# A change to a kernel

A Trainium2 kernel in Tile. Each change is traced through the code before it is run; then its result is given, and at the end why.

## The inputs

From the reference program:

~~~python
D_MODEL = 1024
BATCH = 1
SEQ = 1024
DEPTH = 1
DEC_BATCH = 8
DEC_SEQ = 4
PAST_LEN = 4096
PAGE_SIZE = 128
ATTN_WIDTH = D_MODEL // 2
HEAD_DIM = 64
N_HEADS = ATTN_WIDTH // HEAD_DIM
N_KV_HEADS = 2
GROUP = N_HEADS // N_KV_HEADS
KV_WIDTH = N_KV_HEADS * HEAD_DIM
WINDOW = 128
POOL_WIDTH = D_MODEL - ATTN_WIDTH
POOL_WINDOWS = (2, 4, 8, 16)
N_POOL_GROUPS = len(POOL_WINDOWS)
POOL_GROUP_WIDTH = POOL_WIDTH // N_POOL_GROUPS
POOL_STATE = max(POOL_WINDOWS) - 1
IN_WIDTH = ATTN_WIDTH + 2 * KV_WIDTH + POOL_WIDTH
MIX_WIDTH = ATTN_WIDTH + POOL_WIDTH
D_FF = ((8 * D_MODEL + 3 * 256 - 1) // (3 * 256)) * 256
PLE_DIM = 256
EPS = 1e-6
kernel_name = "hymba_pool_swa_sink_decoder_step"
_drawn_inputs = setup_inputs
def setup_inputs(seed: int = 0) -> dict:
    key = jax.random.key(seed)
    ks = jax.random.split(key, 24)
    f32 = jnp.float32
    def nrm(k, shape, scale):
        return jax.random.normal(k, shape, f32) * scale
    def gain(k, shape):
        return 1.0 + 0.1 * jax.random.normal(k, shape, f32)
    return {
        "x_prompt": nrm(ks[0], (BATCH, SEQ, D_MODEL), 1.0),
        "x_sample": nrm(ks[1], (DEC_BATCH, DEC_SEQ, D_MODEL), 1.0),
        "p_prompt": nrm(ks[2], (DEPTH, BATCH, SEQ, PLE_DIM), 1.0),
        "p_sample": nrm(ks[3], (DEPTH, DEC_BATCH, DEC_SEQ, PLE_DIM), 1.0),
        "cache_k": nrm(ks[4], (DEPTH, DEC_BATCH, WINDOW, N_KV_HEADS, HEAD_DIM), 1.0),
        "cache_v": nrm(ks[5], (DEPTH, DEC_BATCH, WINDOW, N_KV_HEADS, HEAD_DIM), 1.0),
        "state_pool": nrm(ks[6], (DEPTH, DEC_BATCH, POOL_STATE, POOL_WIDTH), 1.0),
        "norm_mix_pre": gain(ks[7], (DEPTH, D_MODEL)),
        "norm_mix_post": gain(ks[8], (DEPTH, D_MODEL)),
        "norm_ffn_pre": gain(ks[9], (DEPTH, D_MODEL)),
        "norm_ffn_post": gain(ks[10], (DEPTH, D_MODEL)),
        "w_in": nrm(ks[11], (DEPTH, D_MODEL, IN_WIDTH), D_MODEL ** -0.5),
        "w_out": nrm(ks[12], (DEPTH, MIX_WIDTH, D_MODEL), MIX_WIDTH ** -0.5),
        "attn_sinks": nrm(ks[13], (DEPTH, N_HEADS), 0.5),
        "w_pool": nrm(ks[14], (DEPTH, N_POOL_GROUPS, POOL_GROUP_WIDTH, POOL_GROUP_WIDTH), POOL_GROUP_WIDTH ** -0.5),
        "pool_scale": gain(ks[15], (DEPTH, POOL_WIDTH)),
        "w_gate": nrm(ks[16], (DEPTH, D_MODEL, D_FF), D_MODEL ** -0.5),
        "w_up": nrm(ks[17], (DEPTH, D_MODEL, D_FF), D_MODEL ** -0.5),
        "w_down": nrm(ks[18], (DEPTH, D_FF, D_MODEL), D_FF ** -0.5),
        "w_ple": nrm(ks[19], (DEPTH, PLE_DIM, D_MODEL), PLE_DIM ** -0.5),
        "w_ple_gate": nrm(ks[20], (DEPTH, D_MODEL, D_MODEL), D_MODEL ** -0.5),
    }
def setup_inputs(seed=0):
    import zlib
    import numpy as np
    out = dict(_drawn_inputs(seed))
    spreads = {}
    factors = {'attn_sinks': 8.0}
    for name, (base, spread) in spreads.items():
        noise = np.random.default_rng([zlib.crc32(name.encode()), seed]).standard_normal(out[name].shape)
        drawn = base * np.exp(spread * noise) if base else spread * noise
        out[name] = __import__('jax').numpy.asarray(drawn.astype(out[name].dtype))
    for name, factor in factors.items():
        out[name] = (out[name] * factor).astype(out[name].dtype)
    return out
~~~

## The kernel

This version passes the check below. Parts that the changes do not touch are left out, as marked.

~~~python
from contextlib import ExitStack
import numpy as np
import concourse.bass as bass
import concourse.tile as tile
from concourse import mybir
from concourse._compat import with_exitstack
from concourse.masks import make_identity
F32 = mybir.dt.float32
F32R = mybir.dt.float32r
AF = mybir.ActivationFunctionType
ALU = mybir.AluOpType
AX = mybir.AxisListType
P = 128
D = 1024
KC = D // P
SEQ = 1024
NDEC, DSEQ = 8, 4
T = SEQ + NDEC * DSEQ
G = 3
N = T // G
NS = (N,) * G
OFF = tuple(N * g for g in range(G + 1))
NX = N
TB = 3
WIN = 128
NB = SEQ // WIN
PW = (2, 4, 8, 16)
PST = 15
FFC = 22
REST = 2
PLE_DIRECT = 4
LEFT = FFC - 1
TRIPLES = 2 * LEFT // 3
W_LOOK = 6
BLOCKS = 9
DECODE = (
    (2, "C02", "P5", "-", "P2"),
    (1, "v15", "P1", "-", "P2"),
    (0, "v19", "P0", "+", "v15"),
    (0, "v28", "v15", "+", "P3"),
    (0, "C10", "v19", "+", "P3"),
# ... lines 42 to 51 left out
    (12, "v18", "v17", "-", "P9"),
    (13, "C21", "P13", "-", "v18"),
    (13, "C20", "v30", "-", "C21"),
    (14, "C11", "v18", "-", "P14"),
)
COPIED = (1, 5, 9, 11)
PRODUCTS = {"first": (0, 1, 2, 3, 4, 5, 9), "last": (6, 7, 8, 10, 11, 12, 13, 14)}
KEPT = ("C00", "P5", "P9")
EARLY_EMBED = 2
SIDE = (0, 1, 2)
PLE = 256
EPS = 1e-6
NEG = -1.0e30
UPRE = 16
UEXT = PST + DSEQ
ULEN = UPRE + SEQ + NDEC * UEXT
W_PAIRS = 4
W_RAW = 3
WARM = 9
A_SLOTS = 28
@with_exitstack
def trunk_kernel(
    ctx: ExitStack,
    tc: tile.TileContext,
    x,
    p,
# ... lines 78 to 85 left out
    w_pg,
    w_ple,
    gains,
    pscale,
# ... lines 90 to 105 left out
):
    nc = tc.nc
    te, ve, se, ge = nc.tensor, nc.vector, nc.scalar, nc.gpsimd
    cpool = ctx.enter_context(tc.tile_pool(name="cpool", bufs=1))
    apool = ctx.enter_context(tc.tile_pool(name="apool", bufs=1))
    top = ctx.enter_context(ExitStack())
    def open_pool(name, bufs=1):
        return top.enter_context(tc.tile_pool(name=name, bufs=bufs, reuse_waits="tile"))
    wpool, spool, fpool = open_pool("wpool"), open_pool("spool", 2), open_pool("fpool")
    psum = ctx.enter_context(tc.tile_pool(name="psum", bufs=8, space=bass.MemoryType.PSUM))
    dpool = ctx.enter_context(tc.tile_pool(name="dpool", bufs=1, space=bass.MemoryType.DRAM))
    cnt = [0]
    def nm(s):
        cnt[0] += 1
        return f"{s}{cnt[0]}"
    def act_tile(shape, dt=F32, s="a"):
        return apool.tile(shape, dt, tag="a", bufs=A_SLOTS, name=nm(s))
    def half(g, dt=F32, s="h"):
        return act_tile([P, 4, NS[g]], dt, s)
    pinned = [False]
    def mt(out, src):
        ins = te.transpose(out, src, ident)
        if pinned[0]:
            tc.keep_in_program_order(ins)
    def mm(*args, **kw):
        ins = te.matmul(*args, **kw)
        if pinned[0]:
            tc.keep_in_program_order(ins)
    def bank():
        return psum.tile([P, 512], F32, tag="b", name=nm("b"))
    def tmp(n, s="t", dt=F32):
        return spool.tile([P, n], dt, tag="tmp", bufs=tmps[0], name=nm(s), padded_shape=[P, NX])
    tmps = [6]
    def const(shape, src=None, s="c", dt=F32, pool=None):
        t = (pool or cpool).tile(shape, dt, name=nm(s))
        if src is not None:
            nc.scalar.dma_start(t, src)
        return t
# ... lines 144 to 163 left out
    def fix(ins):
        if fixed[0]:
            tc.keep_in_program_order(ins)
    def split(hi, lo, src, eng=ve):
        fix(se.copy(hi, src))
        fix(eng.tensor_tensor(lo, src, hi.bitcast(F32), op=ALU.subtract))
    raws, pairs = {}, {}
    def w_load(j):
        if j >= limit[0] or j in raws:
            return
        src, shape = plan[j]
        t = wpool.tile(shape, F32, tag="wr", bufs=W_RAW, name=nm("wr"))
        nc.sync.dma_start(t, src)
        raws[j] = t
    def w_tile(shape, s):
        return wpool.tile(shape, F32R, tag="wp", bufs=2 * W_PAIRS, name=nm(s))
    def w_split(j):
        if j >= limit[0] or j in pairs:
            return
        w_load(j)
        shape = plan[j][1]
        hi, lo = w_tile(shape, "wh"), w_tile(shape, "wl")
        split(hi, lo, raws[j])
        pairs[j] = (hi, lo)
    lazy = [False]
    def weights(j, ahead=W_PAIRS - 1):
        for i in range(j, j + (0 if lazy[0] else ahead) + 1):
            w_split(i)
            w_load(i + 1)
        return pairs[j]
    def add_plan(src, shape):
        plan.append((src, shape))
        return len(plan) - 1
    U0 = [add_plan(w_in[6 + c], [P, KC, P]) for c in range(4)]
    WK = add_plan(w_in[0], [P, KC, P])
    WV = add_plan(w_in[1], [P, KC, P])
    WQ = [add_plan(w_in[2 + c], [P, KC, P]) for c in range(4)]
    WOP = [add_plan(w_out_a[1, j], [P, 4, 256]) for j in range(2)]
    WOA, WO = [[], [], []], [[None] * 4, [None] * 4]
# ... lines 203 to 209 left out
    def gemm(ps, ops, start=True, stop=True):
        last = len(ops) - 1
        for i, (wh, wl, xh, xl) in enumerate(ops):
            mm(ps, wh, xh, start=start and i == 0, stop=False)
            mm(ps, wh, xl, start=False, stop=False)
            mm(ps, wl, xh, start=False, stop=stop and i == last)
    def ops8(w, xs):
        wh, wl = w
        return [
            (wh[:, k, :], wl[:, k, :], xs[k // 4][0][:, k % 4, :], xs[k // 4][1][:, k % 4, :])
            for k in range(KC)
        ]
    def rstd_first(acc):
# ... lines 223 to 227 left out
        sd = spool.tile([P, TB], F32, tag="sd", name=nm("sd"))
        fix(se.activation(sd, sm[:, :TB], AF.Sqrt, bias=epst, scale=1.0 / D))
        fix(ve.reciprocal(sd, sd))
        hl = spool.tile([P, 2, TB], F32R, tag="hl", name=nm("hl"))
# ... lines 232 to 248 left out
    def rstd_steps(acc, wait=14, keep=lambda ins: ins):
        w = acc.shape[1] // 4
        sm = bank()
        for j in range(4):
            mm(sm[32 * j : 32 * j + 32, :w], ones[:, :32], acc[:, j * w : (j + 1) * w], start=True, stop=True)
        t = act_tile([P, 2 * (TB * P + w)], F32R, "dg")
        dgs = [t[:, h * TB * P : h * TB * P + 4 * w] for h in range(2)]
        hl = t[:, 2 * TB * P :].rearrange("p (h k) -> p h k", h=2)
        sd = cpool.tile([P, w], F32, tag="sw", bufs=2, name=nm("sw"))
        keep(se.activation(sd, sm[:, :w], AF.Sqrt, bias=epst, scale=1.0 / D))
        keep(ve.reciprocal(sd, sd))
        keep(ve.tensor_copy(hl[:, 0], sd))
        keep(ve.tensor_tensor(hl[:, 1], sd, hl[:, 0].bitcast(F32), op=ALU.subtract))
        for h in range(2):
            part = hl[:, h].bitcast(F32).unsqueeze(1).to_broadcast([P, 4, w])
            leads = lead.unsqueeze(2).to_broadcast([P, 4, w])
            keep(ve.tensor_tensor(dgs[h].rearrange("p (i k) -> p i k", i=4), leads, part, op=ALU.mult))
        yield 6, wait
        ps = bank()
        for h in range(2):
            mm(ps[:, : 4 * w], ones_r, dgs[h], start=h == 0, stop=h == 1)
        return ps[:, : 4 * w]
    def acc_rows():
        t = act_tile([P, 4, NX], s="acc")
        return [t[:, g, : NS[g]] for g in range(G)]
    def sum_halves(sqs, acc, eng=ve):
        a, b = sqs
        fix(eng.tensor_tensor(a, a, b, op=ALU.add))
        fix(eng.tensor_tensor(a[:, 0:2, :], a[:, 0:2, :], a[:, 2:4, :], op=ALU.add))
        fix(eng.tensor_tensor(acc, a[:, 0, :], a[:, 1, :], op=ALU.add))
    def bc4(r):
        return r.unsqueeze(1).to_broadcast([P, 4, r.shape[1]])
    def load(dst, src):
        tc.keep_in_program_order(nc.sync.dma_start(dst, src))
    tc.keep_in_program_order(se.activation(const([P, 1]), epst, AF.Sqrt))
    warm = bank()
    for _ in range(WARM):
        te.matmul(warm[:, :P], ones, ones, start=True, stop=True)
    xr = {}
    def x_load(g, h, n=1):
        xr[g, h] = half(g, s="xr")
        for c in range(0, 4, 4 // n):
            cs = slice(c, c + 4 // n)
            k = slice(4 * h + c, 4 * h + c + 4 // n)
            load(xr[g, h][:, cs, :], x[:, k, OFF[g] : OFF[g + 1]])
    xs, acc1, r1 = [[None] * 2 for _ in range(G)], acc_rows(), [None] * G
    def x_low(g, h, *cs):
        hi, lo = xs[g][h]
        for c in cs:
            gc = gn[:, 0, 4 * h + c : 4 * h + c + 1]
            fix(
                ve.scalar_tensor_tensor(
                    lo[:, c, :], xr[g, h][:, c, :], gc, hi[:, c, :].bitcast(F32), op0=ALU.mult, op1=ALU.subtract
                )
            )
    def x_operand(g, h, lows=4):
        xs[g][h] = half(g, F32R), half(g, F32R)
        for c in range(4):
            gc = gn[:, 0, 4 * h + c : 4 * h + c + 1]
            fix(se.activation(xs[g][h][0][:, c, :], xr[g, h][:, c, :], AF.Identity, scale=gc))
            if c < lows:
                x_low(g, h, c)
    def x_squares(g, *hs):
        for h in hs:
            fix(se.activation(xr[g, h], xr[g, h], AF.Square))
    def x_sums(g):
        sum_halves([xr[g, h] for h in range(2)], acc1[g])
    def u_load(c, h):
        j = U0[c]
        if h == 0:
            shape = plan[j][1]
            raws[j] = act_tile(shape) if c == 3 else wpool.tile(shape, F32, tag="wr", bufs=W_RAW, name=nm("wr"))
        load(raws[j][:, 4 * h : 4 * h + 4, :], plan[j][0][:, 4 * h : 4 * h + 4, :])
    def u_split(c, h):
        j = U0[c]
        if h == 0:
            pairs[j] = w_tile(plan[j][1], "wh"), w_tile(plan[j][1], "wl")
        split(*(t[:, 4 * h : 4 * h + 4, :] for t in pairs[j]), raws[j][:, 4 * h : 4 * h + 4, :])
# ... lines 327 to 356 left out
        load(dst, src)
    wpl = wpool.tile([P, 4, P], F32, tag="wr", bufs=W_RAW, name="wpl")
    nc.sync.dma_start(wpl, w_pool)
    mixp, mixa = [None] * G, [None] * G
    def mix_tiles(g):
        return half(g, F32R, "mh"), half(g, F32R, "ml")
    wpl2 = fpool.tile([P, 2, 4, P], F32R, name=nm("wpl"))
    wplh, wpll = wpl2[:, 0], wpl2[:, 1]
    sts = fpool.tile([P, 8 * NDEC * PST + 4 * 16 + 4 * PST], F32, name=nm("sts"))
    n = 4 * NDEC * PST
    stt, pso = (sts[:, i * n : (i + 1) * n].rearrange("p (c b t) -> p c b t", c=4, t=PST) for i in range(2))
    pfx = sts[:, 2 * n : 2 * n + 64].rearrange("p (c t) -> p c t", c=4)
    ppo = sts[:, 2 * n + 64 :].rearrange("p (c t) -> p c t", c=4)
    nc.scalar.dma_start(pfx, pfix)
    nc.sync.dma_start(stt, st)
    def toks(a, g):
        lo, hi = UPRE + OFF[g], UPRE + min(SEQ, OFF[g + 1])
        parts = [(a[:, lo:hi], slice(0, hi - lo))]
        if hi - lo < NS[g]:
            d = a[:, UPRE + SEQ : ULEN].rearrange("p (b t) -> p b t", t=UEXT)
            parts.append((d[:, :, PST:], slice(hi - lo, NS[g])))
        return parts
    def like(a, v):
        return a.rearrange("p (b t) -> p b t", t=DSEQ) if len(v.shape) == 3 else a
    us, ups = [], {}
    for c in range(4):
        ue = act_tile([P, ULEN])
        ge.memset(ue[:, 0:UPRE], 0.0)
        us.append(ue)
    def u_decode(c):
        return us[c][:, UPRE + SEQ : ULEN].rearrange("p (b t) -> p b t", t=UEXT)
    def u_prod(c, g, h):
        if h == 0:
            ups[c, g] = bank()
        ps = ups[c, g][:, : NS[g]]
        wh, wl = pairs[U0[c]]
        xh, xl = xs[g][h]
        second, third = [(wh, xl), (wl, xh)][:: -1 if (c, g, h) == (0, 0, 0) else 1]
        for k in range(4):
            mm(ps, wh[:, 4 * h + k, :], xh[:, k, :], start=h == 0 and k == 0, stop=False)
            mm(ps, second[0][:, 4 * h + k, :], second[1][:, k, :], start=False, stop=False)
        for k in range(4):
            mm(ps, third[0][:, 4 * h + k, :], third[1][:, k, :], start=False, stop=h == 1 and k == 3)
    def u_evict(c, g):
        for v, cols in toks(us[c], g):
            fix(ve.tensor_tensor(v, like(ups[c, g][:, cols], v), like(r1[g][:, cols], v), op=ALU.mult))
    def u_norm(steps, g):
        try:
            next(steps)
        except StopIteration as e:
            fix(se.copy(acc1[g], e.value))
            r1[g] = acc1[g]
# ... lines 409 to 474 left out
    def u_mix(c):
        for g in range(G):
            ps = bank()
            hi, lo = mixp[g][0][:, c, :], mixp[g][1][:, c, :]
            gemm(ps[:, : NS[g]], [(wplh[:, c, :], wpll[:, c, :], hi, lo)])
            gc = psc[:, c : c + 1]
            se.activation(hi, ps[:, : NS[g]], AF.Identity, scale=gc)
            ve.scalar_tensor_tensor(lo, ps[:, : NS[g]], gc, hi.bitcast(F32), op0=ALU.mult, op1=ALU.subtract)
    qkv = []
    def project(i, j, g):
        ps = bank()
        gemm(ps[:, : NS[g]], ops8(weights(j), xs[g]))
        ve.tensor_tensor(qkv[i][:, OFF[g] : OFF[g + 1]], ps[:, : NS[g]], r1[g], op=ALU.mult)
    PROJ = [WK, WV, *WQ]
# ... lines 489 to 541 left out
    def softmax(*parts):
        scale = 0.125
        held = []
        for t, nh, sk, nsk in parts:
            mx = spool.tile([P, nh], F32, tag="mx", name=nm("mx"))
            fix(ve.tensor_reduce(mx, t, axis=AX.X, op=ALU.max))
            nmx = spool.tile([P, nh], F32, tag="nmx", name=nm("nmx"))
            fix(ve.scalar_tensor_tensor(nmx, mx, -scale, nsk, op0=ALU.mult, op1=ALU.min))
            es = spool.tile([P, nh], F32, tag="es", name=nm("es"))
# ... lines 551 to 553 left out
        for (t, nh, _, _), (nmx, es) in zip(parts, held):
            se.activation(es, es, AF.Exp)
            sm = spool.tile([P, nh], F32, tag="sm", name=nm("sm"))
# ... lines 557 to 561 left out
        for (t, nh, _, _), (_, es), sm in zip(parts, held, sums):
# ... lines 563 to 566 left out
    def m4(i):
        return am[:, i, :].unsqueeze(1).to_broadcast([P, 4, WIN])
    def v4(a):
        return a.rearrange("p (c k) -> p c k", k=WIN)
# ... lines 571 to 573 left out
        lo = b * WIN + WIN - nk
# ... lines 575 to 605 left out
    def weigh(t):
        for kv in range(2):
            hs = slice(4 * kv, 4 * kv + 4)
            softmax((t[:, hs, :], 4, skp[:, hs], nskp[:, hs]))
    def turned(b, t):
        ptc = act_tile([P, 8, WIN])
        ptp = act_tile([P, 8, WIN]) if b else None
        for kv in range(2):
            ps = bank()
            hs = slice(4 * kv, 4 * kv + 4)
            for c in range(4):
                mt(ps[:, c * P : (c + 1) * P], t[:, 4 * kv + c, :])
            fix(ve.tensor_tensor(ptc[:, hs, :], v4(ps), m4(2), op=ALU.mult))
            if b:
                fix(ve.tensor_tensor(ptp[:, hs, :], v4(ps), m4(3), op=ALU.mult))
        return ptc, ptp
# ... lines 622 to 642 left out
    NK = 2 * WIN + NDEC * DSEQ
# ... lines 644 to 656 left out
        for rows, ps in sides:
# ... lines 658 to 662 left out
    def dturned(t):
        pt = act_tile([P, 6, P])
        n = NDEC * DSEQ
        ps, pn = bank(), bank()
        for i in range(4):
            mt(ps[:, i * P : (i + 1) * P], t[:, i // 2, i % 2 * P : (i % 2 + 1) * P])
        for kv in range(2):
            mt(pn[:n, kv * P : (kv + 1) * P], t[:, kv, 2 * WIN :])
        se.copy(pt[:, 0:4, :], ps.rearrange("p (b c) -> p b c", c=P))
        se.copy(pt[:n, 4:6, :], pn[:n, : 2 * P].rearrange("p (b c) -> p b c", c=P))
        return pt
# ... lines 674 to 694 left out
    def out_pool(m, g):
        wh, wl = weights(WOP[m // 2], 1)
        cols = slice((m % 2) * P, (m % 2 + 1) * P)
        ps = bank()
        hi, lo = mixp[g]
        gemm(ps[:, : NS[g]], [(wh[:, k, cols], wl[:, k, cols], hi[:, k, :], lo[:, k, :]) for k in range(4)])
        se.copy(ys[g][0][:, m, :], ps[:, : NS[g]])
    acc = acc_rows()
    def squares_into(acc_g, src, first, eng=ve):
        if first:
            se.activation(acc_g, src, AF.Square)
        else:
            sq = tmp(src.shape[-1], "sq")
            se.activation(sq, src, AF.Square)
            eng.tensor_tensor(acc_g, acc_g, sq, op=ALU.add)
    def out_attn(m, g):
        wh, wl = weights(WOA[(g + 1) % 3][m // 2], 1)
        cols = slice((m % 2) * P, (m % 2 + 1) * P)
        ps = bank()
        hi, lo = mixa[g]
        gemm(ps[:, : NS[g]], [(wh[:, k, cols], wl[:, k, cols], hi[:, k, :], lo[:, k, :]) for k in range(4)])
        yv = ys[g][0][:, m, :]
        ve.tensor_tensor(yv, yv, ps[:, : NS[g]], op=ALU.add)
        squares_into(acc[g], yv, m == 0 and g != 1)
        se.activation(yv, yv, AF.Identity, scale=gn[:, 1, m : m + 1])
    def out_proj(m, g):
        w = weights(WO[g != 2][m], int(g == 2 and m < KC - 1))
        ps = bank()
        if ys[g][1] is None:
            ys[g][1] = half(g, s="y")
        ops = ops8(w, [mixa[g], mixp[g]])
        gemm(ps[:, : NS[g]], ops[:4], stop=False)
        if g != 2:
            turn(12)
        gemm(ps[:, : NS[g]], ops[4:], start=False)
        se.activation(ys[g][1][:, m - 4, :], ps[:, : NS[g]], AF.Identity, scale=gn[:, 1, m : m + 1])
        squares_into(acc[g], ps[:, : NS[g]], (m, g) == (4, 1))
# ... lines 732 to 736 left out
    def filler(n):
        for _ in range(n):
            if fill:
                f, *at = fill.pop(0)
                f(*at)
    order = [6, 7, 5, 0, 1, 2, 3, 4]
# ... lines 743 to 781 left out
    x1d = [[dpool.tile([P, 4, NS[g]], F32, name=nm("x1d")) for _ in range(2)] for g in range(G)]
# ... lines 783 to 785 left out
    def busy(n):
        dve[0] = max(dve[0], now[0]) + n
    def turn(n):
        now[0] += n
        for ch in sorted([ch for ch in chains if ch[2]] or chains, key=lambda ch: ch[3]):
            while ch in chains and max(ch[1], dve[0] if ch[3] else 0) <= now[0]:
                try:
                    load, wait = next(ch[0])
                except StopIteration:
                    chains.remove(ch)
                    break
                busy(load)
                ch[1] = dve[0] + wait
    def chain(steps, wait=0, alone=False, low=0):
        chains.append([steps, now[0] + wait, alone, low])
    def finish():
        while chains:
            ch = min(chains, key=lambda ch: ch[3])
            if next(ch[0], ch) is ch:
                chains.remove(ch)
    def until(ready):
        while not ready():
            ch = min(chains, key=lambda ch: ch[3])
            if next(ch[0], ch) is ch:
                chains.remove(ch)
    def flat(t):
        return t[0][0], t[0][1], t[1][0], t[1][1]
    def f_operand(src, g, eng=ve):
        hi, lo = half(g, F32R, "fh"), half(g, F32R, "fl")
        split(hi, lo, src, eng)
        return hi, lo
    def plus(out, a, b, eng=ve):
        eng.tensor_tensor(out, a, b, op=ALU.add)
    def minus(out, a, b, eng=ve):
        eng.tensor_tensor(out, a, b, op=ALU.subtract)
    HB = {}
    V = {}
    def f_parts(g):
        f0, f1 = ys[g]
# ... lines 825 to 837 left out
        (f0, f1), _, (f02, f12) = ys
# ... lines 839 to 841 left out
        HB[2] = f_operand(V["d"], 0)
# ... lines 843 to 845 left out
        HB[1] = f_operand(V["d"], 0)
# ... lines 847 to 849 left out
        HB[0] = f_operand(V["d"], 0)
# ... lines 851 to 854 left out
        HB[9] = f_operand(s9, 0)
        yield 10, 0
    def sums_last():
        while 9 not in HB:
            yield 0, 6
        (s, u), (f0, f1), (f02, f12) = ys
# ... lines 861 to 864 left out
        x = half(0, s="vx")
        minus(x, u, s)
        yield 10, 0
        HB[6] = f_operand(x, 0)
        yield 10, 0
        x = half(0, s="vx")
        plus(x, s, f12)
        yield 10, 0
        HB[7] = f_operand(x, 0)
        yield 10, 0
        plus(f12, u, f12)
        yield 10, 0
        HB[8] = f_operand(f12, 0)
        yield 10, 0
        minus(f0, f1, f0)
        yield 10, 0
        HB[10] = f_operand(s, 0)
        yield 10, 0
        plus(f02, s, f02)
        yield 10, 0
        HB[11] = f_operand(f02, 0)
        yield 10, 0
        plus(f02, f02, f0)
        yield 10, 0
        while not kept:
            yield 0, 6
        HB[12] = f_operand(f02, 0)
        yield 10, 0
        HB[14] = f_operand(f0, 0)
        yield 10, 0
    def ffn_steps(g):
        r = yield from rstd_steps(acc[g])
        for yh, xh in zip(ys[g], x1[g]):
            ve.tensor_tensor(yh, yh, bc4(r), op=ALU.mult)
            plus(xh, xh, yh)
            se.activation(yh, xh, AF.Square)
            yield 20, 0
        yield 0, 13
        sum_halves(ys[g], acc[g])
        yield 20, 6
        r = yield from rstd_steps(acc[g])
        for h in range(2):
            nc.sync.dma_start(x1d[g][h], x1[g][h])
            for c in range(4):
                k = 4 * h + c
                ve.scalar_tensor_tensor(
                    ys[g][h][:, c, :], x1[g][h][:, c, :], gn[:, 2, k : k + 1], r, op0=ALU.mult, op1=ALU.mult
                )
            yield 14, 0
        yield from f_parts(g)
    ed = [[dpool.tile([P, 4, N], F32, name=nm("ed")) for _ in range(2)] for g in range(G)]
    hid_d = [[dpool.tile([P, min(4, FFC - c), N], F32, name=nm("hd")) for c in range(0, FFC, 4)] for g in range(G)]
    pls = [None] * G
    praw = [None] * G
    def pl_split():
        for g in (2, 0, 1):
            split(*pls[g], praw[g], ge)
    def pl_load():
        for g in (2, 0, 1):
            pl = half(g, F32R, "pl")
            pls[g] = pl[:, 0:2, :], pl[:, 2:4, :]
            praw[g] = act_tile([P, 2, NS[g]])
            nc.sync.dma_start(praw[g], p[:, :, OFF[g] : OFF[g + 1]])
    pinned[0] = True
    chain(ffn_steps(2), 8, low=1)
    for g in (0, 1):
        for kind in ("attn", "proj")[:: 1 - 2 * g]:
            if (kind, g) == ("proj", 0):
                for m in range(4, KC):
                    weights(WO[1][m], 0)
                    busy(7.5)
            for m in range(4):
                if kind == "attn":
                    out_attn(m, g)
                    busy(5.5 + 7.5 * (m % 2))
# ... lines 940 to 942 left out
                turn(12)
        chain(ffn_steps(g), 14, low=2 * g)
        if g == 0:
            pl_load()
            pl_split()
    top.close()
    bpool, spool, wpool = open_pool("bpool"), open_pool("spool1", 2), open_pool("wpool1")
    tmps[0] = 11
    LOADS, WALK, made = [], [], [0]
    def walk(kind, n, srcs):
        WALK.append((kind, len(LOADS), len(srcs)))
        LOADS.extend(srcs)
        made[0] += n
        return made[0] - n
    def by_halves(w):
        return [w[:, 0:4, :], w[:, 4:8, :]]
    def walk_direct(*ws):
        srcs = [b for w in ws for b in by_halves(w)]
        return walk("direct", len(srcs), srcs)
    def walk_rest(i):
        return walk("direct", REST, [w_dl[i][:, c, :] for c in range(REST)])
    def triple_rows(t):
        c = 3 * (t // 2)
        return ((c + 2, 0), (c + 2, 1), (c + 1, 1)) if t % 2 else ((c, 0), (c, 1), (c + 1, 0))
    def products(kind, t):
        return (3, 4, 5, 2, 1, 0, 9) if (kind, t) == ("first", 0) else PRODUCTS[kind]
    def walk_triple(t, kind):
        order = {"first": ((0, 0), (1, 0), (0, 1), (1, 1)) if t == 0 else ((1, 1), (0, 0), (1, 0), (0, 1)), "last": ((0, 1), (2, 1), (0, 0), (2, 0), (1, 0), (1, 1))}[kind]
        rows = [by_halves(w_gu[r]) for r in triple_rows(t)]
        return walk(kind, len(PRODUCTS[kind]), [rows[i][j] for i, j in order])
    def walk_seven(a1, a2):
        return walk("seven", 7, [*by_halves(a1), by_halves(a2)[1], by_halves(a2)[0]])
    def walk_ab(m):
        return walk_direct(w_dn4[0, m % 4, m // 4], w_dn4[1, m % 4, m // 4])
    EM = [walk("direct", EARLY_EMBED, [w_ple[i] for i in range(EARLY_EMBED)])]
    L0 = walk_direct(w_gu[LEFT, 0], w_gu[LEFT, 1])
    L2 = walk_direct(w_gu[LEFT, 0], w_gu[LEFT, 1])
    TR = {("first", t): walk_triple(t, "first") for t in range(TRIPLES)}
    L1 = walk_direct(w_gu[LEFT, 0], w_gu[LEFT, 1])
    TR.update({("last", t): walk_triple(t, "last") for t in range(TRIPLES)})
    EM.append(walk("direct", 4 - EARLY_EMBED, [w_ple[i] for i in range(EARLY_EMBED, 4)]))
    DN = [[walk_seven(*w_dn4[s][j]) for j in range(4)] for s in range(2)]
    CD = [[], []]
    for i in range(2):
        CD[0].append((walk_rest(i), [walk_direct(w_dn2[j, i]) for j in range(2)]))
    AB = [walk_ab(m) for m in range(KC)]
    for i in range(2):
        CD[1].append((walk_rest(i), [walk_direct(w_dn2[j, i]) for j in range(2)]))
    PD = [walk_direct(w_pg[m]) for m in range(PLE_DIRECT)]
    PG = {i: walk_seven(w_pg[2 * i], w_pg[2 * i + 1]) for i in range(PLE_DIRECT // 2, KC // 2)}
    LATE = [walk_direct(w_pg[m]) for m in range(KC)]
    blocks = []
    def block():
        return bpool.tile([P, 512], F32, tag="wb", bufs=BLOCKS, name=nm("wb"))
    can = [0]
    def free(n):
        can[0] += n
        for src in LOADS[len(blocks) : can[0]]:
            t = block()
            nc.sync.dma_start(t if len(src.shape) == 2 else t.rearrange("p (c m) -> p c m", m=src.shape[2]), src)
            blocks.append(t)
    AW = []
    def a_out(src):
        t = wpool.tile([P, 2, 512], F32R, tag="wp", bufs=W_LOOK + 2, name=nm("wp"))
        split(t[:, 0], t[:, 1], src)
        busy(4.5)
        AW.append(t)
    def a_first(blocks, leading):
        def fresh(f, a, b):
            x = block()
            f(x, a, b, ge)
            a_out(x)
        def plain():
            fresh(plus, a00, a10)
            yield
            fresh(plus, a01, a11)
            yield
            fresh(plus, a00, a01)
        def by_a11(*order):
            for f in order:
                f()
                yield
        lower = lambda: fresh(minus, a00, a11)
        if leading:
            a00, a10, a01, a11 = blocks
            yield from plain()
            free(1)
            yield
            yield from by_a11(lambda: a_out(a00), lower)
            free(1)
            a_out(a11)
            yield
        else:
            a11, a00, a10, a01 = blocks
            yield from by_a11(lambda: a_out(a11), lower, lambda: a_out(a00))
            yield from plain()
            free(2)
            yield
        fresh(plus, a10, a11)
        free(2)
        yield
    def a_last(a01, a21, a00, a20, a10, a11):
        minus(a01, a01, a21, ge)
        a_out(a01)
        yield
        plus(a00, a00, a01, ge)
        a_out(a00)
        free(1)
        yield
        a_out(a21)
        yield
        minus(a00, a00, a20, ge)
        a_out(a00)
        free(1)
        yield
        a_out(a20)
        yield
        plus(a10, a10, a20, ge)
        free(1)
        plus(a11, a11, a10, ge)
        a_out(a11)
        yield
        plus(a21, a21, a11, ge)
        a_out(a21)
        free(2)
        yield
        a_out(a10)
        free(1)
        yield
    def a_seven(a11, a12, a22, a21):
        a_out(a11)
        yield
        a_out(a12)
        yield
        a_out(a22)
        yield
        minus(a21, a11, a21, ge)
        minus(a22, a22, a21, ge)
        a_out(a22)
        yield
        a_out(a21)
        free(1)
        yield
        plus(a11, a11, a22, ge)
        a_out(a11)
        free(1)
        yield
        minus(a12, a12, a22, ge)
        a_out(a12)
        free(2)
        yield
    def a_walk():
        free(BLOCKS)
        kind_at = [""]
        for (kind, b, n), (then, *_) in zip(WALK, [*WALK[1:], ("",)]):
            if kind == "direct":
                for i in range(n):
                    a_out(blocks[b + i])
                    free(0 if then == "first" and i == n - 1 else 1)
                    yield
            elif kind == "first":
                yield from a_first(blocks[b : b + n], kind_at[0] != "first")
                kind_at[0] = kind
                free(0 if then == "first" else 1)
            elif kind == "last":
                yield from a_last(*blocks[b : b + n])
            else:
                yield from a_seven(*blocks[b : b + n])
    walker = a_walk()
    def a_need(k, upto=None):
        want = k + 1 + W_LOOK if upto is None else upto
        while len(AW) < want:
            if next(walker, walker) is walker:
                break
        return AW[k]
    def in_fours(t):
        return tuple(t[:, i].rearrange("p (c m) -> p c m", m=P) for i in range(2))
    def ops4(w, x):
        return [(w[0][:, k, :], w[1][:, k, :], x[0][:, k, :], x[1][:, k, :]) for k in range(4)]
    def hid_store(c, g, t):
        nc.sync.dma_start(hid_d[g][c // 4][:, c % 4, :], t)
    def left(g, at):
        until(lambda: fs[g] is not None)
        ps = direct(at, fs[g])[:, :N]
        sl = tmp(N, "sl")
        se.activation(sl, ps, AF.Silu)
        ps = direct(at + 2, fs[g])[:, :N]
        ve.tensor_tensor(sl, sl, ps, op=ALU.mult)
        busy(2.8)
        hid_store(LEFT, g, sl)
    def embeds(i):
        t = a_need(EM[0] + i if i < EARLY_EMBED else EM[1] + i - EARLY_EMBED)
        wh, wl = (t[:, h].rearrange("p (k m) -> p k m", k=2) for h in range(2))
        for r in range(2):
            m = 2 * i + r
            cols = slice(r * P, (r + 1) * P)
            for g in (2, 0, 1):
                ph, pl = pls[g]
                ps = bank()
                gemm(ps[:, :N], [(wh[:, k, cols], wl[:, k, cols], ph[:, k, :], pl[:, k, :]) for k in range(2)])
                turn(6)
                e = tmp(N, "e")
                se.copy(e, ps[:, :N])
                nc.sync.dma_start(ed[g][m // 4][:, m % 4, :], e)
    st_d = [dpool.tile([P, len(KEPT), N], F32, name=nm("st")) for _ in range(TRIPLES)]
    gates, ups = {}, {}
    def row_done(at, g, c, eng):
        c_, up = at
        at = c_, g
        if up:
            ups[at] = c
        else:
            sl = tmp(N, "sl")
            se.activation(sl, c, AF.Silu)
            gates[at] = sl
        if at in gates and at in ups:
            sl, u = gates.pop(at), ups.pop(at)
            eng.tensor_tensor(sl, sl, u, op=ALU.mult)
            hid_store(*at, sl)
    kept = {}
    def kept_load(t):
        kept[t] = act_tile([P, len(KEPT), N], s="kp")
        nc.sync.dma_start(kept[t], st_d[t])
    def triple(kind, t):
        rows = triple_rows(t)
        val = {}
        if kind == "last":
            if t + 1 < TRIPLES:
                kept_load(t + 1)
            for i, name in enumerate(KEPT):
                val[name] = kept[t][:, i, :]
        own = set()
        order = products(kind, t)
        todo = [d for d in DECODE if d[0] in order]
        for i, q in enumerate(order):
            until(lambda: q in HB)
            w = in_fours(a_need(TR[kind, t] + i))
            ps = bank()
            gemm(ps[:, :N], ops4(w, HB[q]))
            turn(12)
            if (kind, t, i) == ("first", TRIPLES - 1, 2):
                kept_load(0)
            name = f"P{q}"
            if q in COPIED:
                val[name] = tmp(N, "pc")
                own.add(name)
                se.copy(val[name], ps[:, :N])
            else:
                val[name] = ps[:, :N]
            if name in KEPT and kind == "first":
                nc.sync.dma_start(st_d[t][:, KEPT.index(name), :], val[name])
            for d in list(todo):
                _, out, a, op, b = d
                if not (a in val and b in val):
                    continue
                todo.remove(d)
                later = {v for e in todo for v in e[2::2]} | (set(KEPT) if kind == "first" else set())
                over = [v for v in (a, b) if v in own and v not in later]
                to = val[over[0]] if over else tmp(N, out)
                (plus if op == "+" else minus)(to, val[a], val[b])
                busy(2.8)
                val[out] = to
                if out[0] != "C":
                    own.add(out)
                if out[0] == "C":
                    if out in KEPT:
                        nc.sync.dma_start(st_d[t][:, KEPT.index(out), :], to)
                    row_done(rows[int(out[1])], SIDE[int(out[2])], to, ve if kind == "first" else ge)
    def product(w, x):
        ps = bank()
        gemm(ps[:, :N], ops4(w, x))
        turn(12)
        return ps[:, :N]
    def direct(at, xs2, ps=None, start=True, stop=True):
        ps = bank() if ps is None else ps
        for h in range(2):
            gemm(ps[:, :N], ops4(in_fours(a_need(at + h)), xs2[h]), start and h == 0, stop and h == 1)
            turn(12)
        return ps
    def add(out, a, ps):
        ve.tensor_tensor(out, a, ps, op=ALU.add)
        busy(2.8)
    def seven(base, x7, done):
        def prod(i, x):
            return product(in_fours(a_need(base + i)), x7[x])
        p1 = tmp(N, "p1")
        se.copy(p1, prod(0, "B11"))
        c11 = tmp(N, "c11")
        add(c11, p1, prod(1, "B21"))
        done("C11", c11)
# ... lines 1233 to 1245 left out
    h7, hidf = {}, {}
    def h_load(s):
        for g in (0, 1):
            hidf[g] = [half(g, s="hf") for _ in range(2)]
            for k in range(2):
                nc.sync.dma_start(hidf[g][k], hid_d[g][2 * s + k])
    nxt = {}
    def h_operand(name, src):
        nxt[name] = f_operand(src, 0)
    def h_ahead():
        (b11, b21), (b12, b22) = hidf[0], hidf[1]
        h_operand("B11", b11)
        yield 10, 0
        minus(b11, b12, b11)
        yield 10, 0
        v = half(0, s="hv")
        minus(v, b22, b11)
        yield 10, 0
        h_operand("B21", b21)
        yield 10, 0
        minus(b21, b21, v)
        yield 10, 0
        minus(b12, b22, b12)
        hidf["v"] = v
        yield 10, 0
    def h_steps():
        (b11, b21), (b12, b22) = hidf[0], hidf[1]
        for name, src in (("T4", b21), ("T2", hidf["v"]), ("T3", b12), ("T1", b11), ("B22", b22)):
            h_operand(name, src)
            yield 10, 0
# ... lines 1276 to 1292 left out
    def combine():
        for a, b in ((2, 1), (1, 6), (7, 1), (1, 5), (1, 3), (4, 7), (7, 5)):
            ve.tensor_tensor(accp[a], accp[a], accp[b], op=ALU.add)
            busy(9.6)
            yield
        os_[0] = [accp[2], accp[4]]
        os_[1] = [accp[1], accp[7]]
    hid = {}
    raw = {}
    def hid_load(g, blk):
        raw[g, blk] = act_tile([P, hid_d[g][blk].shape[1], N], s="hr")
        nc.sync.dma_start(raw[g, blk], hid_d[g][blk])
    def hid_op(g, blk):
        if (g, blk) not in raw:
            hid_load(g, blk)
        src = raw[g, blk]
        if src.shape[1] == 4:
            hid[g, blk] = f_operand(src, g)
        else:
            t = act_tile([P, 2, src.shape[1], N], F32R, "hq")
            split(t[:, 0], t[:, 1], src)
            hid[g, blk] = t[:, 0], t[:, 1]
    def hid_steps(gs, blks):
        for g in gs:
            for blk in blks:
                hid_op(g, blk)
                yield 10, 10
    acc3 = []
    def do_ab(m):
        ps = direct(AB[m], [hid[2, k] for k in range(2)], stop=False)
        direct(AB[m] + 2, [hid[2, 2 + k] for k in range(2)], ps, start=False)
        if os_[2] is None:
            os_[2] = [half(2, s="o") for _ in range(2)]
        se.copy(os_[2][m // 4][:, m % 4, :], ps[:, :N])
    def o_done(g, m, ps):
        o = os_[g][m // 4][:, m % 4, :]
        add(o, o, ps[:, :N])
        if not acc3:
            acc3.extend(acc_rows())
        squares_into(acc3[g], o, m == 0)
        busy(2.8)
    pend = []
    def do_cd(i, gs, walk, ready=iter(())):
        at, js = walk[i]
        ws = [in_fours(a_need(at + c, at + 6)) for c in range(REST)]
# ... lines 1338 to 1361 left out
    x2d = [[dpool.tile([P, 4, NS[g]], F32, name=nm("x2d")) for _ in range(2)] for g in range(2)]
    def t_sum(name, b7, c0, c1, to):
        (b11, b21), (b12, b22) = c0, c1
        o11, o21, o12, o22 = to
        out, a, b = {
            "T1": (o11, b12, b11),
            "T3": (o12, b22, b12),
            "T2": (o22, b22, o11),
            "T4": (o21, b21, o22),
        }[name]
        minus(out, a, b)
        b7[name] = f_operand(out, 0)
# ... lines 1374 to 1392 left out
    def pair_operand(g, h, xh):
        nc.sync.dma_start(x2d[g][h], xh)
        if (g, h) != (1, 0):
            x27[f"B{h + 1}{g + 1}"] = f_operand(xh, g)
    def pair_steps():
        for g in (0, 1):
            yield from x2_steps(g, pair_operand)
    def t_steps():
        for name in ("T1", "T2", "T4", "T3"):
            t_sum(name, x27, x2[0], x2[1], flat(os_))
            yield 20, 0
        chain(one_steps())
    def one_steps():
        x2s[2] = []
        yield from x2_steps(2, lambda g, h, xh: x2s[2].append(f_operand(xh, g)))
    def out_put(sg, em, xm, m, g):
        ve.tensor_tensor(sg, sg, em, op=ALU.mult)
        busy(2.8)
        yo = tmp(N, "yo")
        plus(yo, sg, xm, ge)
        nc.sync.dma_start(y_o[:, m, OFF[g] : OFF[g + 1]], yo)
    xm, em = [None] * G, [None] * G
    def em_load(g, h):
        em[g] = half(g, s="em")
        nc.sync.dma_start(em[g], ed[g][h])
    def xe_load(h):
        for g in (0, 1):
            xm[g] = half(g, s="xm")
            nc.sync.dma_start(xm[g], x2d[g][h])
            em_load(g, h)
    def do_ple_direct(m):
        if m % 4 == 0:
            xe_load(m // 4)
        for g in (0, 1):
            sg = tmp(N, "sg")
            ps = direct(PD[m], [x27[f"B{h + 1}{g + 1}"] for h in range(2)])
            se.activation(sg, ps[:, :N], AF.Sigmoid)
            out_put(sg, em[g][:, m % 4, :], xm[g][:, m % 4, :], m, g)
    def do_ple_pair(i, items):
        if i % 2 == 0:
            xe_load(i // 2)
        def done(which, c):
            r, g = (int(a) - 1 for a in which[1:])
            m = 2 * i + r
            se.activation(c, c, AF.Sigmoid)
            out_put(c, em[g][:, m % 4, :], xm[g][:, m % 4, :], m, g)
        seven(items, x27, done)
    def do_ple_one(m):
        if m % 4 == 0:
            em_load(2, m // 4)
        sg = tmp(N, "sg")
        se.activation(sg, direct(LATE[m], x2s[2])[:, :N], AF.Sigmoid)
        out_put(sg, em[2][:, m % 4, :], x2[2][m // 4][:, m % 4, :], m, 2)
    def embed_steps():
        pl_load()
        yield 0, 12
        pl_split()
    for i in range(EARLY_EMBED):
        embeds(i)
    left(0, L0)
    left(2, L2)
    for t in range(TRIPLES):
        triple("first", t)
    left(1, L1)
    for t in range(TRIPLES):
        if t == TRIPLES - 5:
            h_load(0)
            chain(h_ahead(), 48, low=1)
        if t == TRIPLES - 1 and EARLY_EMBED < 4:
            chain(embed_steps(), 48)
        triple("last", t)
    finish()
    h7.update(nxt)
    chain(h_steps())
    for i in range(EARLY_EMBED, 4):
        embeds(i)
    finish()
    h7.update(nxt)
    for j in range(4):
        if j == 0:
            nxt = {}
        if j == 1:
            h_load(1)
            chain(h_ahead(), 48, low=1)
        if j == 3:
            finish()
        do_dn_pair(0, j, DN[0][j], h_steps() if j == 3 else ())
    h7.update(nxt)
    for j in range(4):
        if j == 2:
# ... lines 1483 to 1485 left out
        if j == 3:
            chain(hid_steps((0, 1), (4, 5)), 24)
        do_dn_pair(1, j, DN[1][j])
    finish()
    ready = combine()
    chain(hid_steps((2,), range(4)), 60)
# ... lines 1492 to 1514 left out
_OUTS = [
# ... lines 1516 to 1524 left out
def _layout(i):
# ... lines 1526 to 1545 left out
    out = {
# ... lines 1547 to 1561 left out
        "sink_d": np.tile(np.repeat(sinks.reshape(2, 4).T, 8, axis=0), (4, 1)),
# ... lines 1563 to 1570 left out
def kernel(**inputs):
# ... lines 1572 to 1575 left out
    for name, a in _layout(inputs).items():
        arrays[f"in_{name}_dram"] = a
        args.append(nc.dram_tensor(f"in_{name}_dram", a.shape, mybir.dt.from_np(a.dtype), kind="ExternalInput").ap())
    for name, shape in _OUTS:
        args.append(nc.dram_tensor(f"out_{name}_dram", shape, F32, kind="ExternalOutput").ap())
# ... lines 1581 to 1597 left out
~~~

## The check

Each version is built for the chip and then run in the instruction-level simulator with its race detector on. The run must end, and the outputs must be finite and agree with the reference within bounds. A version can fail by a data race, a semaphore race, a deadlock, NaN or inf, wrong values, a read of memory that it has not written, or a refusal by the build. The simulator fills memory that was never written with NaN and refuses most reads of bytes that still belong to an earlier tile. Tile gives a tile its slot at its first write; tiles of one tag take their slots in the order in which the code first writes them, while other ready work may be reordered; a deadlock over slots is found when the kernel is built. The race detector takes semaphore waits and drains, with what follows from them, as order. Queue order serves between TensorE's matmuls and transposes, except in the row-tile case below; on another engine it does not order a compute instruction's write after an earlier compute instruction's read, whatever the distance. It also counts as data races, when nothing orders them, two engines on one PSUM bank and 32-partition quadrant, reads included; two matmuls from different row tiles of one tiling mode into one bank and quadrant; and two Pool instructions in which different Q7 cores both read or both write the same 16 partitions, the cores being counted from each operand's start partition. A wait on an engine's compute instruction covers its earlier compute instructions. Most reads of SBUF or PSUM bytes last written under another tensor's name are refused, padding included.

## Change 1, to the kernel above

~~~diff
--- before.py
+++ after.py
@@ -31,8 +31,9 @@
 PLE_DIRECT = 4
 LEFT = FFC - 1
 TRIPLES = 2 * LEFT // 3
-W_LOOK = 6
-BLOCKS = 9
+W_LOOK = 4
+BLOCKS = 7
+SPLIT = 3
 DECODE = (
     (2, "C02", "P5", "-", "P2"),
     (1, "v15", "P1", "-", "P2"),
@@ -55,9 +56,8 @@
     (14, "C11", "v18", "-", "P14"),
 )
 COPIED = (1, 5, 9, 11)
-PRODUCTS = {"first": (0, 1, 2, 3, 4, 5, 9), "last": (6, 7, 8, 10, 11, 12, 13, 14)}
+PRODUCTS = {"first": (0, 1, 2, 3, 4, 5, 9), "last": (6, 7, 8, 10, 11, 12, 13, 14), "full": tuple(range(15))}
 KEPT = ("C00", "P5", "P9")
-EARLY_EMBED = 2
 SIDE = (0, 1, 2)
 PLE = 256
 EPS = 1e-6
@@ -68,7 +68,7 @@
 W_PAIRS = 4
 W_RAW = 3
 WARM = 9
-A_SLOTS = 28
+A_SLOTS = 30
 @with_exitstack
 def trunk_kernel(
     ctx: ExitStack,
@@ -360,9 +360,9 @@
     mixp, mixa = [None] * G, [None] * G
     def mix_tiles(g):
         return half(g, F32R, "mh"), half(g, F32R, "ml")
-    wpl2 = fpool.tile([P, 2, 4, P], F32R, name=nm("wpl"))
+    wpl2 = act_tile([P, 2, 4, P], F32R)
     wplh, wpll = wpl2[:, 0], wpl2[:, 1]
-    sts = fpool.tile([P, 8 * NDEC * PST + 4 * 16 + 4 * PST], F32, name=nm("sts"))
+    sts = act_tile([P, 8 * NDEC * PST + 4 * 16 + 4 * PST])
     n = 4 * NDEC * PST
     stt, pso = (sts[:, i * n : (i + 1) * n].rearrange("p (c b t) -> p c b t", c=4, t=PST) for i in range(2))
     pfx = sts[:, 2 * n : 2 * n + 64].rearrange("p (c t) -> p c t", c=4)
@@ -886,12 +886,16 @@
         yield 10, 0
         plus(f02, f02, f0)
         yield 10, 0
-        while not kept:
-            yield 0, 6
         HB[12] = f_operand(f02, 0)
-        yield 10, 0
-        HB[14] = f_operand(f0, 0)
-        yield 10, 0
+        ts = [tmp(N, "vt") for _ in range(4)]
+        for c in range(4):
+            se.copy(ts[c], f0[:, c, :])
+        yield 10, 0
+        hi, lo = half(0, F32R, "fh"), half(0, F32R, "fl")
+        for c in range(4):
+            split(hi[:, c, :], lo[:, c, :], ts[c])
+        HB[14] = hi, lo
+        yield 12, 0
     def ffn_steps(g):
         r = yield from rstd_steps(acc[g])
         for yh, xh in zip(ys[g], x1[g]):
@@ -949,6 +953,7 @@
     bpool, spool, wpool = open_pool("bpool"), open_pool("spool1", 2), open_pool("wpool1")
     tmps[0] = 11
     LOADS, WALK, made = [], [], [0]
+    TWICE = range(TRIPLES - SPLIT, TRIPLES)
     def walk(kind, n, srcs):
         WALK.append((kind, len(LOADS), len(srcs)))
         LOADS.extend(srcs)
@@ -965,22 +970,22 @@
         c = 3 * (t // 2)
         return ((c + 2, 0), (c + 2, 1), (c + 1, 1)) if t % 2 else ((c, 0), (c, 1), (c + 1, 0))
     def products(kind, t):
-        return (3, 4, 5, 2, 1, 0, 9) if (kind, t) == ("first", 0) else PRODUCTS[kind]
+        return (3, 4, 5, 2, 1, 0, 9) if (kind, t) == ("first", TWICE[0]) else PRODUCTS[kind]
     def walk_triple(t, kind):
-        order = {"first": ((0, 0), (1, 0), (0, 1), (1, 1)) if t == 0 else ((1, 1), (0, 0), (1, 0), (0, 1)), "last": ((0, 1), (2, 1), (0, 0), (2, 0), (1, 0), (1, 1))}[kind]
+        order = {"first": ((0, 0), (1, 0), (0, 1), (1, 1)) if t == TWICE[0] else ((1, 1), (0, 0), (1, 0), (0, 1)), "last": ((0, 1), (2, 1), (0, 0), (2, 0), (1, 0), (1, 1)), "full": ((1, 1), (0, 0), (1, 0), (0, 1), (2, 1), (2, 0))}[kind]
         rows = [by_halves(w_gu[r]) for r in triple_rows(t)]
         return walk(kind, len(PRODUCTS[kind]), [rows[i][j] for i, j in order])
     def walk_seven(a1, a2):
         return walk("seven", 7, [*by_halves(a1), by_halves(a2)[1], by_halves(a2)[0]])
     def walk_ab(m):
         return walk_direct(w_dn4[0, m % 4, m // 4], w_dn4[1, m % 4, m // 4])
-    EM = [walk("direct", EARLY_EMBED, [w_ple[i] for i in range(EARLY_EMBED)])]
+    EM = walk("direct", 4, [w_ple[i] for i in range(4)])
     L0 = walk_direct(w_gu[LEFT, 0], w_gu[LEFT, 1])
     L2 = walk_direct(w_gu[LEFT, 0], w_gu[LEFT, 1])
-    TR = {("first", t): walk_triple(t, "first") for t in range(TRIPLES)}
+    TR = {("first", t): walk_triple(t, "first") for t in TWICE}
     L1 = walk_direct(w_gu[LEFT, 0], w_gu[LEFT, 1])
-    TR.update({("last", t): walk_triple(t, "last") for t in range(TRIPLES)})
-    EM.append(walk("direct", 4 - EARLY_EMBED, [w_ple[i] for i in range(EARLY_EMBED, 4)]))
+    TR.update({("full", t): walk_triple(t, "full") for t in range(TRIPLES - SPLIT)})
+    TR.update({("last", t): walk_triple(t, "last") for t in TWICE})
     DN = [[walk_seven(*w_dn4[s][j]) for j in range(4)] for s in range(2)]
     CD = [[], []]
     for i in range(2):
@@ -1041,7 +1046,23 @@
         fresh(plus, a10, a11)
         free(2)
         yield
-    def a_last(a01, a21, a00, a20, a10, a11):
+    def a_full(a11, a00, a10, a01, a21, a20):
+        def fresh(f, a, b):
+            x = block()
+            f(x, a, b, ge)
+            a_out(x)
+        a_out(a11)
+        yield
+        fresh(minus, a00, a11)
+        yield
+        a_out(a00)
+        yield
+        fresh(plus, a00, a10)
+        yield
+        fresh(plus, a01, a11)
+        yield
+        fresh(plus, a00, a01)
+        yield
         minus(a01, a01, a21, ge)
         a_out(a01)
         yield
@@ -1050,6 +1071,8 @@
         free(1)
         yield
         a_out(a21)
+        yield
+        fresh(plus, a10, a11)
         yield
         minus(a00, a00, a20, ge)
         a_out(a00)
@@ -1069,6 +1092,34 @@
         a_out(a10)
         free(1)
         yield
+    def a_last(a01, a21, a00, a20, a10, a11):
+        minus(a01, a01, a21, ge)
+        a_out(a01)
+        yield
+        plus(a00, a00, a01, ge)
+        a_out(a00)
+        free(1)
+        yield
+        a_out(a21)
+        yield
+        minus(a00, a00, a20, ge)
+        a_out(a00)
+        free(1)
+        yield
+        a_out(a20)
+        yield
+        plus(a10, a10, a20, ge)
+        free(1)
+        plus(a11, a11, a10, ge)
+        a_out(a11)
+        yield
+        plus(a21, a21, a11, ge)
+        a_out(a21)
+        free(2)
+        yield
+        a_out(a10)
+        free(1)
+        yield
     def a_seven(a11, a12, a22, a21):
         a_out(a11)
         yield
@@ -1094,16 +1145,20 @@
     def a_walk():
         free(BLOCKS)
         kind_at = [""]
+        fresh = "first", "full"
         for (kind, b, n), (then, *_) in zip(WALK, [*WALK[1:], ("",)]):
             if kind == "direct":
                 for i in range(n):
                     a_out(blocks[b + i])
-                    free(0 if then == "first" and i == n - 1 else 1)
+                    free(0 if then in fresh and i == n - 1 else 1)
                     yield
-            elif kind == "first":
-                yield from a_first(blocks[b : b + n], kind_at[0] != "first")
+            elif kind in fresh:
+                if kind == "full":
+                    yield from a_full(*blocks[b : b + n])
+                else:
+                    yield from a_first(blocks[b : b + n], kind_at[0] != "first")
                 kind_at[0] = kind
-                free(0 if then == "first" else 1)
+                free(0 if then in fresh else 1)
             elif kind == "last":
                 yield from a_last(*blocks[b : b + n])
             else:
@@ -1131,7 +1186,7 @@
         busy(2.8)
         hid_store(LEFT, g, sl)
     def embeds(i):
-        t = a_need(EM[0] + i if i < EARLY_EMBED else EM[1] + i - EARLY_EMBED)
+        t = a_need(EM + i)
         wh, wl = (t[:, h].rearrange("p (k m) -> p k m", k=2) for h in range(2))
         for r in range(2):
             m = 2 * i + r
@@ -1180,10 +1235,11 @@
             ps = bank()
             gemm(ps[:, :N], ops4(w, HB[q]))
             turn(12)
-            if (kind, t, i) == ("first", TRIPLES - 1, 2):
-                kept_load(0)
+            if (kind, t, i) == ("full", TWICE[0] - 1, 9):
+                kept_load(TWICE[0])
+                h_load(0)
             name = f"P{q}"
-            if q in COPIED:
+            if q in COPIED and (kind, q) != ("full", 9):
                 val[name] = tmp(N, "pc")
                 own.add(name)
                 se.copy(val[name], ps[:, :N])
@@ -1207,7 +1263,7 @@
                 if out[0] == "C":
                     if out in KEPT:
                         nc.sync.dma_start(st_d[t][:, KEPT.index(out), :], to)
-                    row_done(rows[int(out[1])], SIDE[int(out[2])], to, ve if kind == "first" else ge)
+                    row_done(rows[int(out[1])], SIDE[int(out[2])], to, ve)
     def product(w, x):
         ps = bank()
         gemm(ps[:, :N], ops4(w, x))
@@ -1443,29 +1499,21 @@
         sg = tmp(N, "sg")
         se.activation(sg, direct(LATE[m], x2s[2])[:, :N], AF.Sigmoid)
         out_put(sg, em[2][:, m % 4, :], x2[2][m // 4][:, m % 4, :], m, 2)
-    def embed_steps():
-        pl_load()
-        yield 0, 12
-        pl_split()
-    for i in range(EARLY_EMBED):
+    def h_all():
+        yield from h_ahead()
+        yield from h_steps()
+    for i in range(4):
         embeds(i)
     left(0, L0)
     left(2, L2)
-    for t in range(TRIPLES):
+    for t in TWICE:
         triple("first", t)
     left(1, L1)
-    for t in range(TRIPLES):
-        if t == TRIPLES - 5:
-            h_load(0)
-            chain(h_ahead(), 48, low=1)
-        if t == TRIPLES - 1 and EARLY_EMBED < 4:
-            chain(embed_steps(), 48)
+    for t in range(TWICE[0]):
+        triple("full", t)
+    chain(h_all(), 12, low=1)
+    for t in TWICE:
         triple("last", t)
-    finish()
-    h7.update(nxt)
-    chain(h_steps())
-    for i in range(EARLY_EMBED, 4):
-        embeds(i)
     finish()
     h7.update(nxt)
     for j in range(4):
~~~

### Trace

**1. Hunks in order.**
- Constants: `W_LOOK` 6→4 (tag "wp" 8→6 slots), `BLOCKS` 9→7 (tag "wb"), new `SPLIT = 3`, `PRODUCTS["full"]`, `EARLY_EMBED` removed, `A_SLOTS` 28→30.
- `wpl2` and `sts` move from `fpool` to tag "a".
- `sums_last`: the `while not kept` wait goes; `HB[14]` is split through four "tmp" tiles.
- `TWICE = range(11, 14)`, since `TRIPLES = 2 * 21 // 3` = 14; `walk_triple`, `products`, `EM` and `TR` follow.
- New `a_full`; `a_last` is reprinted unchanged; `a_walk` treats "full" like "first".
- `embeds` indexes one walk; `triple` places `kept_load` and `h_load` at ("full", 10, 9); P9 stays in PSUM in a full triple; `row_done` always uses `ve`.
- Main order: four embeds, two lefts, first 11..13, left 1, full 0..10, last 11..13, with `h_all` as one chain.

**2. Does the walk order equal the consumption order?** The walk registers EM(4), L0, L2, first 11–13, L1, full 0–10, last 11–13, DN. The main code takes embeds 0–3, left(0), left(2), first 11–13, left(1), full 0–10, last 11–13, DN. They agree, and `a_need(EM + i)` indexes from 0.

**3. Does `a_full` emit the operands of products 0..14 in order?** The non-leading `a_first` gives a11, a00−a11, a00, a00+a10, a01+a11, a00+a01 for 0–5 and a10+a11 for 9. `a_last` gives 6, 7, 8, 10–14. `a_full` gives the same six, then a01−a21, a00+that, a21, then `fresh(plus, a10, a11)` for 9, then a00−a20 and the rest. At product 9, a10 and a11 are still unmodified; a10 is first changed by `plus(a10, a10, a20, ge)`, after a20 goes out. That is 15 outputs. The argument order (a11, a00, a10, a01, a21, a20) equals the walk's (1,1),(0,0),(1,0),(0,1),(2,1),(2,0). Values hold.

**4. Does the "wb" ring of 7 hold?** `free(7)` opens seven loads. The last direct before a first or full frees 0, so 6 loads are outstanding and one slot is spare.
- First 11 (leading) frees 1+1+2 = 4 for 4 inputs; 12 and 13 free 2+2. After 13 `then` is "direct", so one more goes out: 7.
- L1 ends with 0: 6. Full has 6 inputs plus the spare for each fresh tile. Frees are 1 after product 7 (a01 dead), 1 after 10 (a00 dead), 1 after a20, 2 after 13 (a11, a21), 1 after 14: six in all. At product 9 live are a00, a21, a10, a11, a20 and one new load, six, and the fresh tile is the seventh.
- After full 10, `then` is "last": free(1), 7 again.

Every load takes a slot whose owner is already finished in code order.

**5. Does `kind_at` agree with the leading order?** Triple 11 starts with `kind_at` "" and so leads; its row order and `products` test `TWICE[0]` = 11. Triples 12 and 13 see "first".

**6. "wp" with 6 slots.** `a_need(at + c, at + 6)` in `do_cd` asks for entries at..at+5, six tiles, two of them held in `ws`. Six slots hold six. Later lookahead beyond them only waits for release of a matmul already emitted, and that matmul does not need the later tile. Part of `do_cd` is left out.

**7. Which rows does each triple finish?** Full 10 (c = 15) has rows (15,0),(15,1),(16,0); its three gates for row 16 wait in "tmp" until last 11, whose rows are (17,0),(17,1),(16,1). In the earlier code an even last left three gates in the same way. Triples 12 and 13 cover 18–20, and left covers 21. The first products must pair their gates and ups, since 14 unpaired firsts would not fit 11 tmps in the passing version.

**8. Does `h_load(0)` read finished rows?** It reads `hid_d[0..1][0..1]`, rows 0–7. Those come from triples 0–5, all emitted as full before triple 10. Tile orders the DRAM reads after the `hid_store` DMAs.

**9. `kept`.** `st_d[11..13]` are written in first 11–13. `kept_load(11)` comes in full 10, and last 11 and last 12 each load t+1. `C00` is also stored by a full triple into an unused slice, harmlessly.

**10. P9 in PSUM.** The Trainium skill's PSUM page says a VectorE instruction may take one tensor from PSUM, a second being read as zeros. The printed use is `(12, "v18", "v17", "-", "P9")`, with v17 a tmp. No DMA reads P9 in a full triple, because that store needs `kind == "first"`. Other DECODE lines are left out. `row_done` on `ve` takes SBUF tiles only.

**11. Tag "a" with 30 slots: can all of HB live at once?** Before `HB[12]`: HB 0–11 and 13 make 26 tiles, plus f02 and f0, 28; hi and lo make 30. f02 is then released: 28+f0 = 29. `HB[14]` needs two; the four `se.copy(ts[c], f0[:, c, :])` end f0's reads first, giving 28, then 30. It fits exactly, provided `fs[1]` lies in HB or is released by left(1); `f_parts` is left out. If it is separate, the tiles wait for left(1), which needs none of products 12 or 14.

**12. Does the tail of HB meet `kept` and h tiles?** After product 9 of full 10, HB 0–5 and 9 (14 tiles) have no further reader. Left: 16, plus `kept[11]` and four hidf, 21. `h_all` starts after full 10, and at most seven steps can fall in last 11 before `kept_load(13)`: B11 2, v 1, B21 2, T4 2 with b21 released. That is 16+4+1+4+2−1 = 26, plus kept 11–13, 29. `kept[13]` gets its slot. Later T tiles may wait for HB releases, but nothing in last 13 needs them. No cycle.

**13. Earlier phase.** `pls` is held for two more embeds, 3 slots longer, against 2 more slots. Its release needs only embeds matmuls, which do not read HB; the rstd matmuls pinned between them need a "dg" tile, so a pile-up there is conceivable. `sums_first` is left out; no printed line shows it. `sts` and `wpl2` take two of the 30, leaving the former 28. Among their writers are still the DMAs and the split, under the same tile.

**14. Space in bytes.** An "a" slot is 4·352·4 = 5632.
- Late phase before: 28·5632 + 9·2048 + 8·4096 + 11·1408 = 224384. After: 168960 + 14336 + 24576 + 15488 = 223360, 1024 less.
- Early phase: tag "a" grows 11264, `fpool` shrinks 4096 + 4352 (4336 padded to 32 bytes) = 8448, so +2816. Known parts: 168960 + 12288 + 32768 + 8448 = 222464. The passing late phase already exceeds 208 KiB, so the builder's limit is above that, up to 229376. The remainder of `fpool` and small tags must fit; part of this is not printed, and the margin seems adequate.

**15. h operands.** `h_all` runs `h_ahead`, then `h_steps`, into `nxt`; `finish()` and `h7.update(nxt)` precede `do_dn_pair`, and `nxt = {}` at j = 0 follows. All seven names are filled.

**16. Tmps in a full triple.** Three gates, C00, copies of P1, P5, P11 and the v values share 11 slots. In-place reuse through `own` limits them; the omitted DECODE lines fix the peak.

**17. Weighing.** No certain fault was found. The riskiest new access is the split of `HB[14]` into the last two of 30 slots, closed by `se.copy(ts[c], f0[:, c, :])` freeing f0 beforehand. Residual risk is a slot deadlock in tags "a" or "tmp". The version is expected to pass.

Verdict before the run: it passes the check (chance of passing: 77 in 100).

### Result

The version passed the check.

## Why change 1 passed

A near version produced NaN or inf:

~~~text
NonfiniteError: hd401_2591 has 45056 nan elements, 25%
~~~

From that version to this one:

~~~diff
--- before.py
+++ after.py
@@ -954,4 +954,5 @@
     tmps[0] = 11
     LOADS, WALK, made = [], [], [0]
+    TWICE = range(TRIPLES - SPLIT, TRIPLES)
     def walk(kind, n, srcs):
         WALK.append((kind, len(LOADS), len(srcs)))
@@ -970,7 +971,7 @@
         return ((c + 2, 0), (c + 2, 1), (c + 1, 1)) if t % 2 else ((c, 0), (c, 1), (c + 1, 0))
     def products(kind, t):
-        return (3, 4, 5, 2, 1, 0, 9) if (kind, t) == ("first", 0) else PRODUCTS[kind]
+        return (3, 4, 5, 2, 1, 0, 9) if (kind, t) == ("first", TWICE[0]) else PRODUCTS[kind]
     def walk_triple(t, kind):
-        order = {"first": ((0, 0), (1, 0), (0, 1), (1, 1)) if t == 0 else ((1, 1), (0, 0), (1, 0), (0, 1)), "last": ((0, 1), (2, 1), (0, 0), (2, 0), (1, 0), (1, 1)), "full": ((1, 1), (0, 0), (1, 0), (0, 1), (2, 1), (2, 0))}[kind]
+        order = {"first": ((0, 0), (1, 0), (0, 1), (1, 1)) if t == TWICE[0] else ((1, 1), (0, 0), (1, 0), (0, 1)), "last": ((0, 1), (2, 1), (0, 0), (2, 0), (1, 0), (1, 1)), "full": ((1, 1), (0, 0), (1, 0), (0, 1), (2, 1), (2, 0))}[kind]
         rows = [by_halves(w_gu[r]) for r in triple_rows(t)]
         return walk(kind, len(PRODUCTS[kind]), [rows[i][j] for i, j in order])
@@ -982,8 +983,8 @@
     L0 = walk_direct(w_gu[LEFT, 0], w_gu[LEFT, 1])
     L2 = walk_direct(w_gu[LEFT, 0], w_gu[LEFT, 1])
-    TR = {("first", t): walk_triple(t, "first") for t in range(SPLIT)}
+    TR = {("first", t): walk_triple(t, "first") for t in TWICE}
     L1 = walk_direct(w_gu[LEFT, 0], w_gu[LEFT, 1])
-    TR.update({("full", t): walk_triple(t, "full") for t in range(SPLIT, TRIPLES)})
-    TR.update({("last", t): walk_triple(t, "last") for t in range(SPLIT)})
+    TR.update({("full", t): walk_triple(t, "full") for t in range(TRIPLES - SPLIT)})
+    TR.update({("last", t): walk_triple(t, "last") for t in TWICE})
     DN = [[walk_seven(*w_dn4[s][j]) for j in range(4)] for s in range(2)]
     CD = [[], []]
@@ -1222,5 +1223,5 @@
         val = {}
         if kind == "last":
-            if t + 1 < SPLIT:
+            if t + 1 < TRIPLES:
                 kept_load(t + 1)
             for i, name in enumerate(KEPT):
@@ -1235,6 +1236,6 @@
             gemm(ps[:, :N], ops4(w, HB[q]))
             turn(12)
-            if (kind, t, i) == ("full", TRIPLES - 1, 9):
-                kept_load(0)
+            if (kind, t, i) == ("full", TWICE[0] - 1, 9):
+                kept_load(TWICE[0])
                 h_load(0)
             name = f"P{q}"
@@ -1506,11 +1507,11 @@
     left(0, L0)
     left(2, L2)
-    for t in range(SPLIT):
+    for t in TWICE:
         triple("first", t)
     left(1, L1)
-    for t in range(SPLIT, TRIPLES):
+    for t in range(TWICE[0]):
         triple("full", t)
     chain(h_all(), 12, low=1)
-    for t in range(SPLIT):
+    for t in TWICE:
         triple("last", t)
     finish()
~~~

The place most likely to break is the early `h_load(0)`. It reads `hid_d[g][2 * s + k]` for g 0 and 1, blocks 0 and 1, which are rows 0–7. By `triple_rows` those rows come from triples 0–5. `TWICE = range(TRIPLES - SPLIT, TRIPLES)` is 11–13, so triples 0–10 run as "full". At `("full", TWICE[0] - 1, 9)` triples 0–5 have stored every side, and the DMA reads written DRAM.

The near version split triples 0–2 instead, and loaded at product 9 of full 13, before any "last". Rows 0–4 then still missed what only "last" gives, among it `C20` and `C21`, which come at product 13, and `C11` at 14.

The message fits: 45056 = 128 × 352 is one row of a [128, 4, 352] tile, 25%. The likely tile is `hid_d[0][0]`. Its row 1 needs triple 1's `C20`, while rows 0, 2 and 3 likely had both parts from "first" (part of DECODE is left out). Block 1, which lacks row 4, would give the same count; the message names only `hd401_2591`.

The rule comes from the check and the message: DRAM never written is NaN. Tile orders a read after writes already traced; it cannot order it after later ones.

On a chip. No chip run of this version is shown, and a pass in the simulator leaves that open.

The trace in hindsight. The forecast was right. Step 8 decided it: it maps `h_load(0)` to rows 0–7 and triples 0–5, all emitted as full before triple 10, which is exactly what the near version broke. Step 17 nevertheless named the split of `HB[14]` as the riskiest access. The recounts 26 and 29 slots, 224384, 223360, +2816 and 222464 bytes agree.

The result settles for the build the slot doubts of steps 11, 12, 13 and 16 and the space doubt of step 14. Steps 10, 11, 13 and 16 rested on left-out lines (`DECODE`, `f_parts`, `sums_first`), step 6 partly on `do_cd`, and step 14's margin on unprinted pool contents.

To carry over. When a change reorders which work is finished in one pass and which in two, list the rows that each early reload reads and check that every store to them is already emitted at that point in the code.
